# A change to a kernel

A Trainium2 kernel in raw Bass. Each change is traced through the code before it is run; then its result is given, and at the end why.

## The inputs

From the reference program:

~~~python
D_MODEL = 2048
BATCH = 1
SEQ = 256
DEPTH = 1
CHUNK = 64
MIX_WIDTH = D_MODEL
ATT_WIDTH = MIX_WIDTH // 2
HG_WIDTH = MIX_WIDTH - ATT_WIDTH
ATT_HEAD_DIM = 128
ATT_HEADS = ATT_WIDTH // ATT_HEAD_DIM
ATT_LEFT_CHUNKS = 8
ATT_BAND = ATT_LEFT_CHUNKS + 1
MAX_REL = 128
HG_EXPAND = 128
HG_HEADS = HG_WIDTH // HG_EXPAND
HG_KDIM = HG_EXPAND
HG_FDIM = HG_HEADS * HG_KDIM
HG_VDIM = HG_WIDTH // HG_HEADS
IN_SPLITS = (ATT_WIDTH, ATT_WIDTH, ATT_WIDTH, ATT_WIDTH, HG_FDIM, HG_FDIM, HG_WIDTH, HG_WIDTH)
IN_COLS = sum(IN_SPLITS)
EPS = 1e-6
MEM_LEN = 256
D_MIX = D_MODEL
POOL_WIDTH = D_MIX // 4
POOL_WINDOWS = (2, 4, 8, 16)
POOL_GROUPS = len(POOL_WINDOWS)
POOL_GROUP_DIM = POOL_WIDTH // POOL_GROUPS
MLA_V_DIM = 128
MLA_HEADS = (D_MIX // 2) // MLA_V_DIM
MLA_NOPE_DIM = 128
MLA_ROPE_DIM = 64
MLA_QK_DIM = MLA_NOPE_DIM + MLA_ROPE_DIM
Q_LORA_RANK = 512
KV_LORA_RANK = 256
X_HEADS = 4
X_WIDTH = D_MIX // 4
X_HEAD_DIM = X_WIDTH // X_HEADS
D_FF = 5632
CONV_WIDTH = 3
def setup_inputs(seed=0):
    out = dict(first_inputs(seed))
    for name, value in second_inputs(seed + 1).items():
        if name != "x":
            out[name + "_2"] = value
    return out
def setup_inputs(seed=0):
    import zlib
    import numpy as np
    out = dict(_drawn_inputs(seed))
    spreads = {}
    factors = {'b_ada': 5.239,
     'q_norm_g': 8.0,
     'k_norm_g': 8.0,
     'lower_bounds': 2.669,
     'g_mix_2': 6.189,
     'g_q_lat_2': 8.0,
     'g_kv_lat_2': 8.0,
     'g_q_mla_2': 8.0,
     'g_k_mla_2': 8.0,
     'g_mem_2': 8.0,
     'g_q_x_2': 8.0,
     'g_k_x_2': 8.0,
     'g_ffn_2': 4.256,
     'conv_b_2': 27.995}
    for name, (base, spread) in spreads.items():
        noise = np.random.default_rng([zlib.crc32(name.encode()), seed]).standard_normal(out[name].shape)
        drawn = base * np.exp(spread * noise) if base else spread * noise
        out[name] = __import__('jax').numpy.asarray(drawn.astype(out[name].dtype))
    for name, factor in factors.items():
        out[name] = (out[name] * factor).astype(out[name].dtype)
    return out
~~~

## The kernel

This version passes the check below. Parts that the changes do not touch are left out, as marked.

~~~python
from collections import deque
from contextlib import ExitStack
import concourse.bass as bass
import numpy as np
from concourse import mybir
F32 = mybir.dt.float32
F32R = mybir.dt.float32r
U8 = mybir.dt.uint8
ALU = mybir.AluOpType
ACT = mybir.ActivationFunctionType
AX = mybir.AxisListType
P = 128
T = 256
D = 2048
KT = D // P
FF = 5632
FT = FF // P
EPS = 1e-6
NEG = -1e30
HEADS = 8
# ... lines 21 to 28 stand in the diff
    at = 0
    for name, n in sizes:
        table[name] = (at, at + n)
        at += n
    return at
NCST = _layout(CST, [("ident", 128), ("rot", 128), ("causal", 128), ("cos", 256), ("sin", 256),
                     ("reset", 256), ("count", 64)])
NVEC = _layout(VEC, [("norm_g", 16), ("b_ada", 48), ("g_mix", 16), ("g_ffn", 16), ("g_mem", 16),
                     ("conv_w", 132), ("conv_b", 44), ("lb", 16), ("pool_scale", 4), ("g_q_lat", 4),
                     ("g_kv_lat", 2), ("q_norm_g", 1), ("k_norm_g", 1), ("hg_norm_g", 1), ("g_q_x", 1),
                     ("g_k_x", 1), ("gq_nope", 1), ("gq_rope", 1), ("gk_nope", 1), ("gk_rope", 1), ("c", 16)])
LEVELS = [0, 1, 2, 4, 8, 16, 32, 64]
def plan():
    def s_tile(w, cols, kts=KT):
        return [(w, kt, cols) for kt in range(kts)]
    out = []
    def stat(w, c):
        out.append(("s", w, s_tile(w, (c,))))
# ... lines 47 to 52 left out
    keep, out = out, mem
# ... lines 54 to 59 left out
    for kt in range(KT):
        ada(1, kt)
        out.append(("p", (0, kt), s_tile("w_ada", (128 * kt,))))
        if kt in (5, 6, 8, 9, 11, 12, 14, 15):
# ... lines 64 to 83 left out
    for j in range(KT):
        if j in (6, 8, 10, 12):
            ada(2, gates.pop(0))
        t = s_tile("w_out", (128 * j,))
        out.append(("s", "w_out", t[8:] + t[:8]))
    for j in (4, 5, 6, 7, 8, 9):
        stat("w_in_2", 128 * j)
    out.append(("s", "w_in_2", s_tile("w_in_2", (1280, 1280))))
    kv, qu = "w_kv_up_2", "w_q_up_2"
    halves = []
    for g in range(2):
        hs = range(4 * g, 4 * g + 4)
        halves.append([(kv, k, (256 * h,)) for h in hs for k in range(2)])
        halves.append([(kv, k, (256 * h + 128,)) for k in range(2) for h in hs])
        both = [(qu, k, (192 * h,)) for h in hs for k in range(4)]
        halves += [both[:8], both[8:]]
        halves.append([(qu, k, (384 * j + 128, 384 * j + 320)) for j in (2 * g, 2 * g + 1) for k in range(4)])
# ... lines 101 to 116 stand in the diff
    for half in range(2):
        for u in range(FT // 2):
            out.append(("s", "w_down_2", [("w_down_2", 2 * u + k, (1024 * half + 128 * j,))
                                          for k in range(2) for j in range(8)]))
    return out
class Flow:
    def __init__(self, sems):
        self.sems = sems
        self.count = dict.fromkeys(sems, 0)
        self.queue = {e: [] for e in ("pe", "act", "dve", "pool", "sp")}
        self.seen = {e: {} for e in self.queue}
    def waits(self, eng, after):
        need = {}
        stack = list(after)
        while stack:
            x = stack.pop()
            if x is None:
                continue
            if isinstance(x, list):
                stack.extend(x)
            elif x[1] > max(self.seen[eng].get(x[0], 0), need.get(x[0], 0)):
                need[x[0]] = x[1]
# ... lines 139 to 144 stand in the diff
            self.count[eng] += 1
            got = (eng, self.count[eng])
        self.queue[eng].append((w, fn, self.sems[eng] if mark else None, 1))
        return got
    def dma(self, sem, fn, after, eng="sp"):
        w = self.waits(eng, after)
        self.count[sem] += 16
        self.queue[eng].append((w, fn, self.sems[sem], 16))
        return (sem, self.count[sem])
    def now(self):
        return [(e, self.count[e]) for e in ("pe", "act", "dve", "pool") if self.count[e]]
    def emit(self, name, eng):
        for w, fn, sem, by in self.queue[name]:
            for s, v in w:
                eng.wait_ge(self.sems[s], v)
            ins = fn(eng)
            if sem is not None:
                ins.then_inc(sem, by)
class Slots:
    def __init__(self, aps, busy=None):
# ... lines 165 to 176 stand in the diff
        slab = ctx.enter_context(nc.sbuf_tensor("slab", [P, (nc.sbuf_top - at[0]) // 4 - 8], F32))
        def sb(name, shape, dtype=F32, size=4):
            t = nc.alloc_sbuf_tensor_at(name, shape, dtype, offset=at[0])
            at[0] += int(np.prod(shape[1:])) * size
            at[0] += (-at[0]) % 32
            return t
        raw = sb("raw", [P, RAW, 2048])
        wh = sb("wh", [P, WS, HALF], F32R)
        wl = sb("wl", [P, WS, HALF], F32R)
        hA = sb("hA", [P, KT, 512], F32R)
        xs = sb("xs", [P, KT, T])
        cs = sb("cs", [P, NCST])
        vs = sb("vs", [P, NVEC])
        mk = sb("mk", [P, len(LEVELS), P], U8, 1)
        wp = sb("wp", [P, 4, P])
        ones = sb("ones", [P, P])
        cols = sb("cols", [P, 160])
        early = nc.alloc_sbuf_tensor_at("early", [P, 4096], F32, offset=at[0])
        hB = sb("hB", [P, KT, 512], F32R)
# ... lines 196 to 198 left out
        ps = [ctx.enter_context(nc.psum_tensor(f"ps{i}", [P, 512], F32)) for i in range(8)]
        names = ["pe", "act", "dve", "pool", "vec", "const", "xin", "min", "cin", "dtin", "out"] + [f"raw{i}" for i in range(RAW)]
        F = Flow({n: ctx.enter_context(nc.semaphore(f"s_{n}")) for n in names})
        def c_(name):
            a, b = CST[name]
            return cs[:, a:b]
        def v_(name, i=0):
            a, _ = VEC[name]
            return vs[:, a + i:a + i + 1]
        def act(o, i, f, *after, **kw):
            return F.op("act", lambda e: e.activation(o, i, f, **kw), after)
        def tt(o, a, b, op, *after, eng="dve"):
            return F.op(eng, lambda e: e.tensor_tensor(o, a, b, op), after)
        def ts(o, a, s1, s2, op0, op1, *after, eng="dve"):
            if op1 is None:
                return F.op(eng, lambda e: e.tensor_scalar(o, a, s1, None, op0), after)
            return F.op(eng, lambda e: e.tensor_scalar(o, a, s1, s2, op0, op1), after)
        def stt(o, a, s, b, op0, op1, *after):
            return F.op("dve", lambda e: e.scalar_tensor_tensor(out=o, in0=a, scalar=s, in1=b, op0=op0, op1=op1), after)
        def recip(o, a, *after):
            return F.op("dve", lambda e: e.reciprocal(o, a), after)
        def copy(o, a, *after):
            return F.op("dve", lambda e: e.tensor_copy(o, a), after)
        def mm(o, l, r, start, stop, *after, mark=False):
            return F.op("pe", lambda e: e.matmul(o, l, r, start=start, stop=stop), after, mark)
        def tr(o, i, *after, mark=False):
            return F.op("pe", lambda e: e.transpose(o, i, c_("ident")), after, mark)
        bank_free = [[] for _ in range(8)]
        k_vec = F.dma("vec", lambda e: e.dma_start(vs[:], vec), [])
        k_ones = F.op("dve", lambda e: e.memset(ones[:], 1.0), [])
        def carve(at, *shape, of=None):
            n = int(np.prod(shape))
            assert at + n <= (NW if of is None else 4096), (at, n)
            ap = (work if of is None else of)[:, at:at + n]
            if len(shape) == 2:
                ap = ap.rearrange("p (a b) -> p a b", a=shape[0])
            if len(shape) == 3:
                ap = ap.rearrange("p (a b c) -> p a b c", a=shape[0], b=shape[1])
            return ap, at + n
# ... lines 238 to 240 left out
        rm, at0 = carve(at0, T)
        low = at0
        kx, at0 = carve(at0, 4, T)
# ... lines 244 to 247 left out
        def rstd_steps(dst, t1, t2, ss, n, after):
            d = ts(t1, ss, 1.0 / n, EPS, ALU.mult, ALU.add, *after)
            k = act(t2, t1, ACT.Ln, d)
            k = act(dst, t2, ACT.Exp, k, scale=-0.5)
            yield
            k1 = tt(t2, dst, dst, ALU.mult, k)
            k1 = stt(t2, t2, -0.5, t1, ALU.mult, ALU.mult, k1)
            k1 = stt(dst, t2, 1.5, dst, ALU.add, ALU.mult, k1)
            return k1, [d]
        def rstd(dst, t1, t2, ss, n, *after):
            g = rstd_steps(dst, t1, t2, ss, n, after)
            next(g)
            try:
# ... lines 261 to 266 stand in the diff
            return tt(hl[:, kt, T:2 * T], src, hi.bitcast(F32), ALU.subtract, a, *after)
        entries = plan()
        w_at = {}
        for n, e in enumerate(entries):
            w_at[n] = sum(1 for x in entries[:n] if (x[0] == "a") == (e[0] == "a"))
        raw_dma = {}
        def issue(j, *after):
            kind = entries[j][0]
            src = ada[w_at[j]] if kind == "a" else wts[w_at[j]]
            r = j % RAW
            raw_dma[j] = F.dma(f"raw{r}", lambda e: e.dma_start(raw[:, r, :], src), after)
        stream = {"event": 0, "half": 0}
        split_tok = {}
        wslot_busy = [[] for _ in range(WS)]
        events = []
        for n, e in enumerate(entries):
            events += [(n, None)] if e[0] in "ap" else [(n, 0), (n, 1)]
        pend = {}
        def want(half):
            while stream["half"] <= half and stream["event"] < len(events):
# ... lines 287 to 289 left out
                if part is None:
                    take = take_ada if entries[n][0] == "a" else take_shift
# ... lines 292 to 298 left out
                src = raw[:, r, part * HALF:(part + 1) * HALF]
# ... lines 300 to 306 left out
        lanes = [deque() for _ in range(4)]
        turn = [0]
        def step():
            turn[0] = (turn[0] + 1) % 4
            lane = lanes[turn[0]]
            if lane:
                try:
                    next(lane[0])
                except StopIteration:
                    lane.popleft()
        def drain():
            while any(lanes):
                step()
        def wait_lane(s):
            while lanes[s]:
                step()
        gb = [0]
        def gemm_bank():
            b = gb[0]
            gb[0] = (b + 1) % 4
            return b
        done_half = [0]
        ahead = [1]
        pace = [4.0]
# ... lines 331 to 355 left out
        def s_tile(hl, htok, then, order=range(KT)):
            b = gemm_bank()
            order = list(order)
            return s_unit([(b, kt, i == 0, i == KT - 1, (lambda k: then(b, k))) for i, kt in enumerate(order)], hl, htok)
# ... lines 360 to 387 left out
        def evac(b, dst, k, busy, r=None, r_tok=None):
            i, lo, was = ev.take()
            a = act(lo, ps[b][:, T:2 * T], ACT.Copy, k, was)
            v = tt(dst, ps[b][:, 0:T], lo, ALU.add, a, k, busy)
            ev.done(i, v)
            bank_free[b] = [v]
            if r is not None:
                v = tt(dst, dst, r, ALU.mult, v, r_tok)
            return v
# ... lines 397 to 400 left out
        def head(banks, pairs, adds, vals, causal, B, then, *after):
            blocks = [(0, 0), (1, 0), (1, 1)] if causal else [(0, 0), (0, 1), (1, 0), (1, 1)]
            n0 = 1 if causal else 2
            S, X = ps[banks[0]], ps[banks[1]]
            for i, (qt, kt) in enumerate(blocks):
                o = S[:, i * P:(i + 1) * P]
                todo = [(q[:, qt * P:(qt + 1) * P], k[:, kt * P:(kt + 1) * P]) for q, k in pairs]
                todo += [(m, c_("ident")) for m in adds(qt, kt)]
                for j, (l, r) in enumerate(todo):
                    k = mm(o, l, r, j == 0, j == len(todo) - 1, *after, bank_free[banks[0]], B["free"],
                           mark=i == len(blocks) - 1 and j == len(todo) - 1)
            n = len(blocks)
            cut = [(0, n0 * P), (n0 * P, n * P)]
            st = B["st"]
            m = [F.op("dve", (lambda a, b, t: lambda e: e.reduce_max(st[:, t:t + 1], S[:, a:b], AX.X))(a, b, t),
                      [k, B["free"]]) for t, (a, b) in enumerate(cut)]
            g = ts(st[:, 2:4], st[:, 0:2], -1.0, None, ALU.mult, None, m)
            pr = B["p"]
            x = [act(pr[:, a:b], S[:, a:b], ACT.Exp, g, k, B["free"], bias=st[:, 2 + t:3 + t], accum_out=st[:, 4 + t:5 + t])
                 for t, (a, b) in enumerate(cut)]
# ... lines 421 to 427 stand in the diff
                j = blocks.index(blk)
                k = tr(X[:, i * P:(i + 1) * P], pr[:, j * P:(j + 1) * P], y, bank_free[banks[1]], k_const, mark=i == n - 1)
            pt = B["pt"]
            k = act(pt[:, 0:n * P], X[:, 0:n * P], ACT.Copy, k, B["free"])
            bank_free[banks[1]] = [k]
            yield
            v, v_tok = vals
            k1 = mm(S[:, 0:T], v[0], pt[:, 0:T], True, False, k, v_tok, bank_free[banks[0]])
            if causal:
                k1 = mm(S[:, P:T], v[1], pt[:, T:T + P], False, True, mark=True)
            else:
                k1 = mm(S[:, 0:T], v[1], pt[:, T:2 * T], False, True, mark=True)
            used = then(S[:, 0:T], k1)
            bank_free[banks[0]] = used
            B["free"] = used + [k1]
        def head_norm(bank, src, dst, gcol, n, B, scale, *after):
            a = act(B["sq"], src, ACT.Square, *after, B["sqfree"])
            yield
            k = mm(ps[bank][:, 0:T], ones[:], B["sq"], True, True, a, k_ones, bank_free[bank], mark=True)
            r, free = rstd(B["r"], B["t1"], B["t2"], ps[bank][:, 0:T], n, k, B["sqfree"])
            bank_free[bank] = free
            if scale != 1.0:
                r = ts(B["r"], B["r"], scale, None, ALU.mult, None, r)
            v = stt(dst, src, gcol, B["r"], ALU.mult, ALU.mult, r, *after)
            B["sqfree"] = [v]
            B["tok"] = v
        memf, a1 = carve(base, KT, T)
        tA, a1 = carve(a1, 6, T)
        cbt, a1 = carve(a1, D)
        cb_at = a1 - D
        ce, a1 = carve(a1, D)
# ... lines 459 to 464 left out
        k_const = F.dma("const", lambda e: e.dma_start(wp[:], wpool), [], "act")
# ... lines 466 to 471 left out
        sqs = Slots([tA[:, 0, :], tA[:, 1, :], ct[:, 0, :], ct[:, 1, :]])
        def sumsq(bank, src, toks, n):
            for kt in range(n):
                i, sq, was = sqs.take()
# ... lines 476 to 483 left out
        first = {}
        def opening():
# ... lines 486 to 493 left out
            for n in range(0, KT + 2, 2):
                for kt, hi in waiting:
                    htB[kt] = tt(hB[:, kt, T:2 * T], memf[:, kt, :], hB[:, kt, 0:T].bitcast(F32), ALU.subtract, hi)
                waiting = []
                for kt in range(n, min(n + 2, KT)):
                    v = stt(memf[:, kt, :], memf[:, kt, :], v_("g_mem", kt), rmem, ALU.mult, ALU.mult, first["mem"], k_m, k_vec)
                    waiting.append((kt, act(hB[:, kt, 0:T], memf[:, kt, :], ACT.Copy, v)))
# ... lines 501 to 548 left out
        for _ in opener:
# ... lines 550 to 552 left out
        kx_tok = [None] * 4
        vx_tok = []
        def mem_k(j):
            def then(b, k):
                v = evac(b, kx[:, j, :], k, k_mask)
                def task():
                    yield from head_norm(4, kx[:, j, :], kx[:, j, :], v_("g_k_x"), P, BK, 1.0, v)
                    kx_tok[j] = BK["tok"]
                lanes[0].append(task())
# ... lines 562 to 570 left out
        drain()
# ... lines 572 to 584 left out
        k1 = tt(oml, l1, t8, ALU.subtract, k)
        k0 = act(lbc, lbc, ACT.Exp, k0)
        k1 = act(oml, oml, ACT.Exp, k1)
# ... lines 588 to 593 left out
        fence = F.now()
        a1 = 0
        fin_ap, a1 = carve(a1, 2, 512, of=early)
        qin_ap, a1 = carve(a1, 2, 512, of=early)
        zin_ap, a1 = carve(a1, 2, 512, of=early)
        kk_, a1 = carve(a1, 512, of=early)
        E_ap, a1 = carve(a1, 512, of=early)
        a1 = base
        bt, a1 = carve(a1, HEADS, T)
        vin_ap, a1 = carve(a1, 2, 2, 512)
        free_lo = a1
        M_ap, a1 = carve(a1, 2, 512)
        E2_ap, a1 = carve(a1, 512)
        assert a1 <= cb_at, (a1, cb_at)
        a1 = cb_at + D
        free_hi = a1
        AT_ap, a1 = carve(a1, 2, 384)
        dl, a1 = carve(a1, 8)
        free_top = a1
        k_dt = F.dma("dtin", lambda e: e.dma_start(bt, dt), [fence], "pool")
        hs = {"free": list(fence), "sqfree": list(fence)}
# ... lines 615 to 761 left out
            def then(bs, k):
                for t in range(2):
                    a = act(dst[:, t, :], ps[bs[t]][:, :], ACT.Copy, k, busy)
                    bank_free[bs[t]] = [a]
                    toks.append(a)
            return then
        pace[0] = PACE_R
        for pr in range(4):
# ... lines 770 to 784 left out
        sets = []
# ... lines 786 to 808 left out
        def chunk_head(h, s, toks, v, v_tok):
# ... lines 810 to 816 left out
            rt, bank_free[banks[0]] = yield from rstd_steps(r, B["sq"], B["t2"], ps[banks[0]][:, :], P, [k, B["free"]])
# ... lines 818 to 820 left out
            def then(po, k):
                O_tok[h] = copy(O[:, h, :], po, k)
                return [O_tok[h]]
            hv = h % 4
            vals = ([v[:, t, hv * P:(hv + 1) * P] for t in range(2)], v_tok)
# ... lines 826 to 828 left out
        pace[0] = PACE_A
        for g in range(2):
# ... lines 831 to 833 left out
            for h in range(4 * g, 4 * g + 4):
# ... lines 835 to 837 left out
                busy = B["free"] + (hs["free"] if h else [])
                B["free"] = busy
                toks = []
# ... lines 841 to 847 left out
        def gated(h, z, ztok):
# ... lines 849 to 857 left out
            hi = act(hB[:, h, 0:T], o, ACT.Copy, k, k_memdone, hs["free"], O_tok[4], O_tok[5])
            yield
            htC[h] = tt(hB[:, h, T:2 * T], o, hB[:, h, 0:T].bitcast(F32), ALU.subtract, hi)
        assert all(O_tok[0:4])
        for h in range(HEADS):
            s = h % 4
            got = []
            while h >= 4 and htC[h - 4] is None:
                step()
            def then(b, k, z=zt_[s], busy=O_tok[0:4] if h < 4 else [htC[h - 4]], got=got):
                got.append(evac(b, z, k, busy))
            k_hA = s_tile(hA, htA, then)
            lanes[s].append(gated(h, zt_[s], got))
        drain()
        want(done_half[0])
        pace[0] = 4.0
        fence = F.now()
# ... lines 875 to 881 stand in the diff
        yv = Slots([yv_ap[:, i, :] for i in range(2)], fence)
# ... lines 883 to 888 stand in the diff
                    v = evac(b, y, k, was)
                    if scale is None:
# ... lines 891 to 896 stand in the diff
                    ht[j] = split(hl, j, y, g, hfree)
                    yv.done(i, ht[j])
                    xtok[j] = v2
                    def task():
                        yield
                        q = mm(ps[first_bank][:, 0:T], ones[:], sq, j == 0, j == n - 1, a, bank_free[first_bank] if j == 0 else None, mark=True)
                        sqs.done(i2, q)
                        mid["sum"] = q
                        if j == n - 1:
                            r, f0 = rstd(rm, rm2, rm3, ps[first_bank][:, 0:T], D, q, mid["rm"])
                            bank_free[first_bank] = f0
                            mid["r"] = r
                    lanes[0].append(task())
                return then
            return make
        ht2 = [None] * KT
        make = residual(hA, ht2, "g_mix", [k_hA], mod[:, 32:48], 4)
# ... lines 914 to 1000 stand in the diff
                b = gemm_bank()
                for i in range(kts):
                    blocks.append((b, at + i, i == 0, i == kts - 1, (lambda b, then: lambda k: then(b, k))(b, then)))
            return s_half(blocks, hB, htL)
        def keep(dst, toks, i):
# ... lines 1006 to 1011 stand in the diff
            bs = [gemm_bank(), gemm_bank()]
            def vals(bs, k):
                vv_tok.clear()
                for t in range(2):
                    a = act(vv[:, t, :], ps[bs[t]][:, :], ACT.Copy, k, batch["free"])
                    bank_free[bs[t]] = [a]
                    vv_tok.append(a)
# ... lines 1019 to 1157 stand in the diff
        for i in range(2):
            g, a1 = carve(a1, T + 2)
            gp.append(g)
        zs = [F.op("dve", (lambda g: lambda e: e.memset(g[:, 0:2], 0.0))(g), [fence]) for g in gp]
        gs = Slots(gp, [fence, zs])
        hid_tok = [None] * FT
        htF = [None] * (2 * FT)
        ring_busy = [[k_hB] for _ in range(KT)]
        def split_hid(n):
            htF[n] = split(hB, n % KT, hid[:, n % FT, :], hid_tok[n % FT], ring_busy[n % KT])
        def gate_then(j):
            def then(b, k):
                i, g, was = gs.take()
                v = evac(b, g[:, 2:T + 2], k, [was, fence], rm, mid["r"])
                hj = hid[:, j, :]
                k1 = ts(hj, g[:, 2:T + 2], v_("conv_w", 88 + j), v_("conv_b", j), ALU.mult, ALU.add, v, fence)
                k1 = stt(hj, g[:, 1:T + 1], v_("conv_w", 44 + j), hj, ALU.mult, ALU.add, k1)
                k1 = stt(hj, g[:, 0:T], v_("conv_w", j), hj, ALU.mult, ALU.add, k1)
                gs.done(i, k1)
                c = act(hj, hj, ACT.Silu, k1)
                hid_tok[j] = tt(hj, hj, rm, ALU.mult, c, mid["r"])
            return then
        def up_then(j):
            def then(b, k):
                i, lo, was = ev.take()
                a = act(lo, ps[b][:, T:2 * T], ACT.Copy, k, was)
                v = tt(lo, ps[b][:, 0:T], lo, ALU.add, a)
                bank_free[b] = [v]
                hid_tok[j] = tt(hid[:, j, :], hid[:, j, :], lo, ALU.mult, v, hid_tok[j])
                ev.done(i, hid_tok[j])
                if j < KT:
                    split_hid(j)
# ... lines 1190 to 1194 left out
        for part in range(2):
            for u in range(FT // 2):
                for kk in range(2):
# ... lines 1198 to 1203 left out
                    for b in range(8):
                        def then(k, b=b, j=8 * part + b):
                            i, lo, was = ev.take()
                            a = act(lo, ps[b][:, T:2 * T], ACT.Copy, k, was)
                            v = tt(lo, ps[b][:, 0:T], lo, ALU.add, a)
                            bank_free[b] = [v]
                            v = tt(xs[:, j, :], xs[:, j, :], lo, ALU.add, v, xtok[j])
                            ev.done(i, v)
                            F.dma("out", lambda e: e.dma_start(out[j * P:(j + 1) * P, :], xs[:, j, :]), [v])
# ... lines 1213 to 1217 left out
        def _(e):
            F.emit("sp", e)
            e.wait_ge(F.sems["out"], F.count["out"])
# ... lines 1221 to 1239 left out
    rot = np.zeros((P, P), f)
# ... lines 1241 to 1275 left out
        for j, (wn, kt, cols) in enumerate(blocks):
# ... lines 1277 to 1286 left out
    for name, src in (("norm_g", "norm_g"), ("b_ada", "b_ada"), ("g_mix", "g_mix_2"), ("g_ffn", "g_ffn_2"),
                      ("g_mem", "g_mem_2"), ("conv_w", "conv_w_2"), ("conv_b", "conv_b_2"), ("lb", "lower_bounds"),
                      ("pool_scale", "pool_scale_2"), ("g_q_lat", "g_q_lat_2"), ("g_kv_lat", "g_kv_lat_2"),
                      ("q_norm_g", "q_norm_g"), ("k_norm_g", "k_norm_g"), ("hg_norm_g", "hg_norm_g"),
                      ("g_q_x", "g_q_x_2"), ("g_k_x", "g_k_x_2"), ("c", "c")):
        put(name, x[src])
    for n, src in (("q", "g_q_mla_2"), ("k", "g_k_mla_2")):
# ... lines 1294 to 1310 left out
~~~

## The check

Each version is built for the chip and then run in the instruction-level simulator with its race detector on. The run must end, and the outputs must be finite and agree with the reference within bounds. A version can fail by a data race, a semaphore race, a deadlock, NaN or inf, wrong values, a read of memory that it has not written, or a refusal by the build. The simulator fills memory that was never written with NaN and refuses most reads of bytes that still belong to an earlier tile.

## Change 1, to the kernel above

~~~diff
--- before.py
+++ after.py
@@ -21,8 +21,9 @@
 RAW = 4
 HALF = 1024
 WS = 4
+PACE_L = 4.0
 PACE_R = 5.0
-PACE_A = 2.0
+PACE_A = 2.4
 CST = {}
 VEC = {}
 def _layout(table, sizes):
@@ -101,16 +102,21 @@
     def tile_halves(c):
         t = s_tile("w_in_2", (c,))
         return [t[:8], t[8:]]
-    line = halves[:5]
-    for j in range(4):
-        line += tile_halves(1344 + 128 * j)
+    line = tile_halves(1344) + tile_halves(1472) + halves[:5]
+    for c in (1600, 1728, 0):
+        line += tile_halves(c)
     line += halves[5:]
-    for j in range(4):
-        line += tile_halves(128 * j)
+    for c in (128, 256, 384):
+        line += tile_halves(c)
+    tails = []
+    for j in range(KT):
+        t = s_tile("w_o_2", (128 * j,))
+        line.append(t[12:] + t[:4])
+        (tails if j < 4 else line).append(t[4:12])
+        if j == 3:
+            line += tails
     for u in range(0, len(line), 2):
         out.append(("x", "second", line[u] + line[u + 1]))
-    for j in range(KT):
-        out.append(("s", "w_o_2", s_tile("w_o_2", (128 * j,))))
     for j in range(FT):
         stat("w_gate_2", 128 * j)
         stat("w_up_2", 128 * j)
@@ -139,6 +145,8 @@
         self.seen[eng].update(need)
         return list(need.items())
     def op(self, eng, fn, after, mark=True):
+        if eng == "pool" and self.count[eng]:
+            after = [after, (eng, self.count[eng])] if isinstance(after, list) else [list(after), (eng, self.count[eng])]
         w = self.waits(eng, after)
         got = None
         if mark:
@@ -165,12 +173,15 @@
         self.aps = aps
         self.busy = [list(busy or []) for _ in aps]
         self.at = 0
+        self.out = [False] * len(aps)
     def take(self):
         i = self.at
+        self.out[i] = True
         self.at = (i + 1) % len(self.aps)
         return i, self.aps[i], self.busy[i]
     def done(self, i, *toks):
         self.busy[i] = list(toks)
+        self.out[i] = False
 def program(nc, wts, ada, xT, memT, cb, cst, vec, msk, wpool, dt, out):
     with ExitStack() as ctx:
         at = [nc.sbuf_base + (-nc.sbuf_base) % 32]
@@ -261,6 +272,15 @@
                 next(g)
             except StopIteration as e:
                 return e.value
+        def rstd_psum(dst, t1, ss, n, after):
+            d = ts(t1, ss, 1.0 / n, EPS, ALU.mult, ALU.add, *after)
+            k = act(dst, t1, ACT.Ln, d)
+            k = act(dst, dst, ACT.Exp, k, scale=-0.5)
+            yield
+            k1 = tt(ss, dst, dst, ALU.mult, k)
+            k1 = stt(ss, ss, -0.5, t1, ALU.mult, ALU.mult, k1)
+            k1 = stt(dst, ss, 1.5, dst, ALU.add, ALU.mult, k1)
+            return k1, [k1]
         def split(hl, kt, src, *after):
             hi = hl[:, kt, 0:T]
             a = act(hi, src, ACT.Copy, *after)
@@ -421,7 +441,7 @@
             bank_free[banks[0]] = m + x
             yield
             g = recip(st[:, 6:8], st[:, 4:6], x)
-            y = [ts(pr[:, a:b], pr[:, a:b], st[:, 6 + t:7 + t], None, ALU.mult, None, g, x) for t, (a, b) in enumerate(cut)]
+            y = [act(pr[:, a:b], pr[:, a:b], ACT.Copy, g, x, scale=st[:, 6 + t:7 + t]) for t, (a, b) in enumerate(cut)]
             yield
             order = [(0, 0), (1, 0), (1, 1)] if causal else [(0, 0), (1, 0), (0, 1), (1, 1)]
             for i, blk in enumerate(order):
@@ -875,7 +895,9 @@
         a1 = base
         rm2, a1 = carve(a1, T)
         rm3, a1 = carve(a1, T)
+        a2 = a1
         sq2, a1 = carve(a1, 2, T)
+        a1 += 32
         yv_ap, a1 = carve(a1, 2, T)
         mixbase = a1
         sqs = Slots([sq2[:, i, :] for i in range(2)], fence)
@@ -883,6 +905,7 @@
         xtok = [k_x] * KT
         mid = {"rm": list(fence)}
         def residual(hl, ht, gcol, hfree, scale, first_bank, n=KT):
+            mid.pop("r", None)
             def make(j):
                 def then(b, k):
                     i, y, was = yv.take()
@@ -891,6 +914,8 @@
                         v2 = tt(xs[:, j, :], xs[:, j, :], y, ALU.add, v, xtok[j])
                     else:
                         v2 = stt(xs[:, j, :], y, scale[:, j:j + 1], xs[:, j, :], ALU.mult, ALU.add, v, xtok[j], gate_tok[j])
+                    while sqs.out[sqs.at]:
+                        step()
                     i2, sq, was2 = sqs.take()
                     a = act(sq, xs[:, j, :], ACT.Square, v2, was2)
                     g = ts(y, xs[:, j, :], v_(gcol, j), None, ALU.mult, None, v2, k_const)
@@ -914,87 +939,92 @@
         late = list(range(8, 16)) + list(range(8))
         for j in range(KT):
             k_hB = s_tile(hB, htC, make(j), late)
-        drain()
+        def rms():
+            while "r" not in mid:
+                step()
+            return mid["r"]
         fence = F.now()
+        mq = [rm2, rm3]
         a1 = mixbase
         zz, a1 = carve(a1, 6, T)
-        zq, zkv = zz[:, 0:4, :], zz[:, 4:6, :]
-        qr_ = zz[:, 0:2, :]
-        E1, a1 = carve(a1, 2, T)
+        kn, qr_ = zz[:, 0:4, :], zz[:, 4:6, :]
         krr, a1 = carve(a1, T)
         krp, a1 = carve(a1, T)
-        kn, a1 = carve(a1, 4, T)
+        qn_, a1 = carve(a1, 4, T)
         vv, a1 = carve(a1, 2, 512)
-        qn_, a1 = carve(a1, 4, T)
+        for _ in range(2):
+            m, a1 = carve(a1, T)
+            mq.append(m)
         sets = []
-        for s in range(2):
+        for s in range(4):
             B = {}
-            B["p"], a1 = carve(a1, 512)
-            B["pt"], a1 = carve(a1, 512)
-            B["st"] = cols[:, 80 + 8 * s:88 + 8 * s]
+            B["sq"], a1 = carve(a1, 512)
+            B["r"], a1 = carve(a1, 512)
+            B["p"], B["pt"] = B["sq"], B["r"]
+            B["st"] = cols[:, 120 + 8 * s:128 + 8 * s]
             B["free"] = list(fence)
-            B["mqfree"] = list(fence)
-            B["mq"], a1 = carve(a1, T)
             sets.append(B)
-        pz, a1 = carve(a1, 16 + T)
-        pd, a1 = carve(a1, 16 + T)
-        extra = [[zz[:, 2, :], zz[:, 3, :], zz[:, 4, :]], [zz[:, 5, :], E1[:, 0, :], E1[:, 1, :]]]
-        lat_tok = {}
-        def lat(name, j, dst):
-            def then(b, k):
-                lat_tok[(name, j)] = evac(b, dst, k, fence, rm, mid["r"])
-            return then
-        for j in range(4):
-            s_tile(hA, ht2, lat("q", j, zq[:, j, :]))
-        for j in range(2):
-            s_tile(hA, ht2, lat("kv", j, zkv[:, j, :]))
+        pz, _ = carve(a2, 16 + T)
+        pd, _ = carve(a2 + 16 + T, 16 + T)
+        gqn, gqr, gqx = (cols[:, 113 + i:114 + i] for i in range(3))
+        k_gains = [ts(gqn, v_("gq_nope"), 192 ** -0.5, None, ALU.mult, None, k_const),
+                   ts(gqr, v_("gq_rope"), 192 ** -0.5, None, ALU.mult, None, k_const),
+                   ts(gqx, v_("g_q_x"), P ** -0.5, None, ALU.mult, None, k_const)]
         htL = [None] * KT
-        def latent_norm(src, toks, n, gname, at, bank):
-            for j in range(n):
-                i, sq, was = sqs.take()
-                a = act(sq, src[:, j, :], ACT.Square, toks[j], was)
-                k = mm(ps[bank][:, 0:T], ones[:], sq, j == 0, j == n - 1, a, bank_free[bank] if j == 0 else None, mark=True)
-                sqs.done(i, k)
-            B = sets[bank % 2]
-            r0 = B["p"][:, 0:T]
-            r1 = B["p"][:, T:512]
-            r2 = B["pt"][:, 0:T]
-            r, f0 = rstd(r0, r1, r2, ps[bank][:, 0:T], n * P, k, B["free"])
-            bank_free[bank] = f0
-            for j in range(n):
-                g = stt(src[:, j, :], src[:, j, :], v_(gname, j), r0, ALU.mult, ALU.mult, r, toks[j])
-                htL[at + j] = split(hB, at + j, src[:, j, :], g, k_hB)
-            B["free"] = [htL[at + n - 1]]
-            return
-            yield
-        lanes[0].append(latent_norm(zq, [lat_tok[("q", j)] for j in range(4)], 4, "g_q_lat", 8, 4))
-        lanes[0].append(latent_norm(zkv, [lat_tok[("kv", j)] for j in range(2)], 2, "g_kv_lat", 0, 5))
+        lat_sum = {}
+        def latent(name, first, n, gname, at, s):
+            B = sets[s]
+            bank = 4 + s
+            toks = []
+            def make(j):
+                def then(b, k):
+                    z = zz[:, first + j, :]
+                    v = evac(b, z, k, fence, rm, rms())
+                    toks.append(v)
+                    while sqs.out[sqs.at]:
+                        step()
+                    i, sq, was = sqs.take()
+                    a = act(sq, z, ACT.Square, v, was)
+                    def task():
+                        yield
+                        q = mm(ps[bank][:, 0:T], ones[:], sq, j == 0, j == n - 1, a, bank_free[bank] if j == 0 else None, mark=True)
+                        sqs.done(i, q)
+                        if j < n - 1:
+                            return
+                        r = B["r"][:, 0:T]
+                        rt, bank_free[bank] = yield from rstd_psum(r, B["sq"][:, 0:T], ps[bank][:, 0:T], n * P, [q, B["free"]])
+                        for x in range(n):
+                            zx = zz[:, first + x, :]
+                            g = stt(zx, zx, v_(gname, x), r, ALU.mult, ALU.mult, rt, toks[x])
+                            htL[at + x] = split(hB, at + x, zx, g, k_hB)
+                        B["free"] = [htL[at + n - 1]]
+                    lanes[s].append(task())
+                return then
+            return [make(j) for j in range(n)]
+        for then in latent("q", 0, 4, "g_q_lat", 8, 1) + latent("kv", 4, 2, "g_kv_lat", 0, 2):
+            s_tile(hA, ht2, then)
         kr_tok = {}
         def kr_then(b, k):
-            v = evac(b, krr, k, fence, rm, mid["r"])
+            v = evac(b, krr, k, fence, rm, rms())
             def task():
+                B = sets[3]
                 g = ts(krp, krr, v_("gk_rope"), None, ALU.mult, None, v, fence)
-                s = act(krr, krr, ACT.Square, g)
-                kr_tok["sq"] = s
-                k1 = mm(ps[6][:, 0:T], c_("rot"), krp, True, True, g, bank_free[6], k_const, mark=True)
-                B = sets[1]
-                t = B["pt"][:, 0:T]
-                u = tt(t, ps[6][:, 0:T], c_("sin"), ALU.mult, k1, B["free"])
+                kr_tok["sq"] = act(krr, krr, ACT.Square, g)
+                yield
+                k1 = mm(ps[7][:, 0:T], c_("rot"), krp, True, True, g, bank_free[7], k_const, mark=True)
+                t = B["sq"][:, 0:T]
+                u = tt(t, ps[7][:, 0:T], c_("sin"), ALU.mult, k1, B["free"])
                 w = tt(krp, krp, c_("cos"), ALU.mult, k1)
                 kr_tok["rope"] = tt(krp, krp, t, ALU.add, u, w)
-                bank_free[6] = [u]
+                bank_free[7] = [u]
                 B["free"] = [kr_tok["rope"]]
-                return
-                yield
-            lanes[1].append(task())
+            lanes[3].append(task())
         s_tile(hA, ht2, kr_then)
-        drain()
-        lat_free = F.now()
         kn_tok = [None] * HEADS
         qn_tok = [None] * HEADS
         qr_tok = [None] * 4
         vv_tok = []
-        batch = {"free": list(lat_free)}
+        batch = {}
         def many(at, kts, thens):
             blocks = []
             for then in thens:
@@ -1006,6 +1036,8 @@
             def then(b, k):
                 toks[i] = evac(b, dst, k, batch["free"])
             return then
+        htD = [None] * KT
+        kl = {}
         def up(g):
             hs = range(4 * g, 4 * g + 4)
             many(0, 2, [keep(kn[:, h % 4, :], kn_tok, h) for h in hs])
@@ -1019,139 +1051,140 @@
             m_half([(bs, k, k == 0, k == 1, (lambda k: vals(bs, k))) for k in range(2)], hB, htL)
             many(8, 4, [keep(qn_[:, h % 4, :], qn_tok, h) for h in hs[:2]])
             many(8, 4, [keep(qn_[:, h % 4, :], qn_tok, h) for h in hs[2:]])
-            return many(8, 4, [keep(qr_[:, j % 2, :], qr_tok, j) for j in (2 * g, 2 * g + 1)])
-        htD = [None] * KT
-        kl = {}
-        def latent_head(h, s):
+            kl["tok"] = many(8, 4, [keep(qr_[:, j % 2, :], qr_tok, j) for j in (2 * g, 2 * g + 1)])
+            for h in hs:
+                lanes[h % 4].append(latent_head(h, h % 4, list(vv_tok)))
+        def split_out(n, po, k, *after):
+            hi = act(hB[:, n, 0:T], po, ACT.Copy, k, *after)
+            htD[n] = tt(hB[:, n, T:2 * T], po, hB[:, n, 0:T].bitcast(F32), ALU.subtract, hi)
+            return [htD[n]]
+        def latent_head(h, s, vt):
             B = sets[s]
-            E = extra[s]
-            banks = (4 + 2 * s, 5 + 2 * s)
-            b0, b1 = banks
+            bank = 4 + s
+            pb = ps[bank]
             half = slice(64 * (h % 2), 64 * (h % 2) + 64)
             j = h // 2
-            sq, r, t1 = E
-            vt = list(vv_tok)
-            t2 = B["p"][:, 0:T]
-            sqr = B["p"][:, T:512]
-            free = B["free"] + lat_free
-            a = act(sq, qn_[:, h % 4, :], ACT.Square, qn_tok[h], free)
-            c = act(sqr[half, :], qr_[half, j % 2, :], ACT.Square, qr_tok[j], free)
-            g = ts(qr_[half, j % 2, :], qr_[half, j % 2, :], vs[half, VEC["gq_rope"][0]:VEC["gq_rope"][0] + 1], None, ALU.mult, None, c, qr_tok[j])
-            yield
-            mm(ps[b0][:, 0:T], ones[:], sq, True, False, a, bank_free[b0])
-            k = mm(ps[b0][:, 0:T], ones[half, :], sqr[half, :], False, True, c, mark=True)
-            k1 = mm(ps[b1][:, 0:T], cs[half, CST["rot"][0]:CST["rot"][1]], qr_[half, j % 2, :], True, True, g, bank_free[b1], mark=True)
-            rt, f0 = rstd(r, t1, t2, ps[b0][:, 0:T], 192, k, free)
-            bank_free[b0] = f0
-            rt = ts(r, r, 192 ** -0.5, None, ALU.mult, None, rt)
-            qt = stt(qn_[:, h % 4, :], qn_[:, h % 4, :], v_("gq_nope"), r, ALU.mult, ALU.mult, rt, a)
-            t = B["pt"][:, 0:T]
-            u = tt(t[half, :], ps[b1][half, 0:T], cs[half, CST["sin"][0]:CST["sin"][1]], ALU.mult, k1, free)
-            bank_free[b1] = [u]
-            w = tt(qr_[half, j % 2, :], qr_[half, j % 2, :], cs[half, CST["cos"][0]:CST["cos"][1]], ALU.mult, k1)
-            w = tt(qr_[half, j % 2, :], qr_[half, j % 2, :], t[half, :], ALU.add, u, w)
-            w = tt(qr_[half, j % 2, :], qr_[half, j % 2, :], r[half, :], ALU.mult, w, rt)
-            a = act(sq, kn[:, h % 4, :], ACT.Square, kn_tok[h], k)
-            yield
-            mm(ps[b0][:, 0:T], ones[:], sq, True, False, a, bank_free[b0])
-            k = mm(ps[b0][:, 0:T], ones[half, :], krr[half, :], False, True, kr_tok["sq"], mark=True)
-            rt, f0 = rstd(r, t1, t2, ps[b0][:, 0:T], 192, k, w, qt)
-            bank_free[b0] = f0
-            kt_ = stt(kn[:, h % 4, :], kn[:, h % 4, :], v_("gk_nope"), r, ALU.mult, ALU.mult, rt, a)
-            kr = t1
-            w2 = tt(kr[half, :], krp[half, :], r[half, :], ALU.mult, rt, kr_tok["rope"])
-            yield
-            o = sq
-            def then(po, k):
-                g = copy(o, po, k, kt_)
-                htD[4 + h] = split(hB, 4 + h, o, g, kl["tok"])
-                return [g, htD[4 + h]]
+            q, k_, qr = qn_[:, h % 4, :], kn[:, h % 4, :], qr_[half, j % 2, :]
+            sq, r = B["sq"], B["r"]
+            sqr, t = r[half, 0:T], r[half, T:512]
+            free = B["free"]
+            a = [act(sq[:, 0:T], q, ACT.Square, qn_tok[h], free), act(sq[:, T:512], k_, ACT.Square, kn_tok[h], free)]
+            c = act(sqr, qr, ACT.Square, qr_tok[j], free)
+            g = act(qr, qr, ACT.Copy, c, k_gains, scale=gqr[half, :])
+            yield
+            k1 = mm(pb[:, 0:T], cs[half, CST["rot"][0]:CST["rot"][1]], qr, True, True, g, bank_free[bank], mark=True)
+            u = tt(t, pb[half, 0:T], cs[half, CST["sin"][0]:CST["sin"][1]], ALU.mult, k1, free)
+            w = tt(qr, qr, cs[half, CST["cos"][0]:CST["cos"][1]], ALU.mult, k1, g, eng="pool")
+            w = tt(qr, qr, t, ALU.add, u, w, eng="pool")
+            bank_free[bank] = [u]
+            yield
+            mm(pb[:, :], ones[:], sq, True, False, a, bank_free[bank])
+            mm(pb[:, 0:T], ones[half, :], sqr, False, False, c)
+            k = mm(pb[:, T:512], ones[half, :], krr[half, :], False, True, kr_tok["sq"], mark=True)
+            rt, bank_free[bank] = yield from rstd_psum(r, sq, pb[:, :], 192, [k, w])
+            qt = stt(q, q, gqn, r[:, 0:T], ALU.mult, ALU.mult, rt, a, k_gains)
+            kt_ = stt(k_, k_, v_("gk_nope"), r[:, T:512], ALU.mult, ALU.mult, rt, a)
+            w = tt(qr, qr, r[half, 0:T], ALU.mult, w, rt, eng="pool")
+            kr = sq[half, 0:T]
+            w2 = tt(kr, krp[half, :], r[half, T:512], ALU.mult, rt, kr_tok["rope"], eng="pool")
+            yield
             vals = ([vv[:, t, (h % 4) * P:(h % 4 + 1) * P] for t in range(2)], vt)
-            B["free"] = [kt_, w2, w, u]
-            yield from head(banks, [(qn_[:, h % 4, :], kn[:, h % 4, :]), (qr_[half, j % 2, :], kr[half, :])],
-                            lambda a, b: [c_("causal")] if a == b else [], vals, True, B, then, qt, w, kt_, w2, k_const)
+            B["free"] = [kt_, w2, w, qt]
+            yield from head((bank, bank), [(q, k_), (qr, kr)], lambda a, b: [c_("causal")] if a == b else [], vals, True, B,
+                            lambda po, k: split_out(4 + h, po, k, kl["tok"]), qt, w, kt_, w2, k_const)
         def cross_head(h, s, src, tok):
             B = sets[s]
-            E = extra[s]
-            X = {"sq": E[0], "r": E[1], "t1": E[2], "t2": B["p"][:, 0:T], "sqfree": B["free"] + lat_free, "tok": None}
-            banks = (4 + 2 * s, 5 + 2 * s)
-            yield from head_norm(banks[0], src, src, v_("g_q_x"), P, X, P ** -0.5, tok)
-            qt = X["tok"]
-            yield
-            o = E[0]
-            def then(po, k):
-                g = copy(o, po, k, qt)
-                htD[12 + h] = split(hB, 12 + h, o, g, k_hB)
-                return [g, htD[12 + h]]
+            bank = 4 + s
+            yield
+            a = act(B["sq"][:, 0:T], src, ACT.Square, tok, B["free"])
+            yield
+            k = mm(ps[bank][:, 0:T], ones[:], B["sq"][:, 0:T], True, True, a, bank_free[bank], mark=True)
+            r = B["r"][:, 0:T]
+            rt, bank_free[bank] = yield from rstd_psum(r, B["sq"][:, 0:T], ps[bank][:, 0:T], P, [k, B["free"]])
+            qt = stt(src, src, gqx, r, ALU.mult, ALU.mult, rt, tok, k_gains)
+            yield
             vals = ([vx[:, t, h * P:(h + 1) * P] for t in range(2)], vx_tok)
             B["free"] = B["free"] + [qt]
-            yield from head(banks, [(src, kx[:, h, :])], lambda a, b: [], vals, False, B, then, qt, kx_tok[h], k_const)
-            B["mqfree"] = list(B["free"])
-        kl["tok"] = None
-        k_up0 = up(0)
-        kl["tok"] = k_up0
-        for h in range(4):
-            lanes[h % 2].append(latent_head(h, h % 2))
-        for j in range(4):
-            def then(b, k, j=j):
-                s = j % 2
-                if j >= 2:
-                    wait_lane(s)
-                tok = evac(b, sets[s]["mq"], k, sets[s]["mqfree"], rm, mid["r"])
-                lanes[s].append(cross_head(j, s, sets[s]["mq"], tok))
+            yield from head((bank, bank), [(src, kx[:, h, :])], lambda a, b: [], vals, False, B,
+                            lambda po, k: split_out(12 + h, po, k, k_hB), qt, kx_tok[h], k_const)
+        def memory_tile(j, s):
+            def then(b, k):
+                lanes[s].append(cross_head(j, s, mq[j], evac(b, mq[j], k, [fence, rms()], rm, rms())))
             s_tile(hA, ht2, then)
-        drain()
-        batch["free"] = F.now()
-        kl["tok"] = up(1)
-        for h in range(4, 8):
-            lanes[h % 2].append(latent_head(h, h % 2))
-        pl = {"free": list(fence)}
-        z0 = F.op("dve", lambda e: e.memset(pz[:, 0:16], 0.0), [fence])
-        z1 = F.op("dve", lambda e: e.memset(pd[:, 0:16], 0.0), [fence])
+        pl = {"free": [], "first": None}
         pools = []
         def pool_then(g):
             def then(b, k):
                 win = (2, 4, 8, 16)[g]
+                if pl["first"] is None:
+                    over = [fence, htL]
+                    pl["first"] = [F.op("pool", (lambda x: lambda e: e.memset(x[:, 0:16], 0.0))(x), over) for x in (pz, pd)]
+                z1 = pl["first"]
                 i, keep_z, was = yv.take()
-                v = evac(b, keep_z, k, was, rm, mid["r"])
-                v = copy(pz[:, 16:16 + T], keep_z, v, pl["free"], z0)
+                v = evac(b, keep_z, k, was, rm, rms())
+                v = copy(pz[:, 16:16 + T], keep_z, v, pl["free"], z1, htL)
                 src, dst, w = pz, pd, 1
                 while w < win:
-                    v = tt(dst[:, 16:16 + T], src[:, 16:16 + T], src[:, 16 - w:16 + T - w], ALU.add, v, z1, pl["free"])
+                    v = tt(dst[:, 16:16 + T], src[:, 16:16 + T], src[:, 16 - w:16 + T - w], ALU.add, v, z1, pl["free"], eng="pool")
                     src, dst, w = dst, src, 2 * w
-                c = ts(dst[:, 16:16 + T], src[:, 16:16 + T], 1.0 / win, None, ALU.mult, None, v)
+                c = ts(dst[:, 16:16 + T], src[:, 16:16 + T], 1.0 / win, None, ALU.mult, None, v, eng="pool")
                 cc = cs[:, CST["count"][0] + 16 * g:CST["count"][0] + 16 * g + 16]
-                c = tt(dst[:, 16:32], dst[:, 16:32], cc, ALU.mult, c)
-                c = tt(keep_z, dst[:, 16:16 + T], keep_z, ALU.subtract, c)
+                c = tt(dst[:, 16:32], dst[:, 16:32], cc, ALU.mult, c, eng="pool")
+                c = tt(keep_z, dst[:, 16:16 + T], keep_z, ALU.subtract, c, eng="pool")
                 pl["free"] = [c]
-                def task():
+                def finish():
                     b2 = gemm_bank()
                     q = mm(ps[b2][:, 0:T], wp[:, g, :], keep_z, True, True, c, bank_free[b2], mark=True)
                     o = ts(keep_z, ps[b2][:, 0:T], v_("pool_scale", g), None, ALU.mult, None, q)
                     bank_free[b2] = [o]
                     htD[g] = split(hB, g, keep_z, o, kl["tok"])
                     yv.done(i, htD[g])
-                    return
-                    yield
-                pools.append(task())
-                if g >= 1:
-                    for _ in pools.pop(0):
-                        pass
+                pools.append(finish)
             return then
-        for g in range(4):
-            k_hA = s_tile(hA, ht2, pool_then(g))
-        while pools:
-            for _ in pools.pop(0):
-                pass
-        drain()
+        def pool_tile(g):
+            return s_tile(hA, ht2, pool_then(g))
+        pace[0] = PACE_L
+        memory_tile(0, 0)
+        memory_tile(1, 3)
+        while any(htL[i] is None for i in (0, 1, 8, 9, 10, 11)):
+            step()
+        batch["free"] = [fence, htL]
+        up(0)
+        memory_tile(2, 1)
+        memory_tile(3, 2)
+        pool_tile(0)
+        while any(htD[4 + h] is None for h in range(4)):
+            step()
+        batch["free"] = F.now()
+        up(1)
+        pools.pop(0)()
+        for g in range(1, 4):
+            k_hA = pool_tile(g)
+            if g > 1:
+                pools.pop(0)()
+        pools.pop(0)()
         want(done_half[0])
+        while any(htD[12 + j] is None for j in range(4)):
+            step()
         fence = F.now()
         mid["rm"] = list(fence)
         ht3 = [None] * KT
         make = residual(hA, ht3, "g_ffn", [k_hA], None, 5)
+        heads_first = [12, 13, 14, 15, 0, 1, 2, 3]
+        banks = [gemm_bank() for _ in range(4)]
+        for j in range(4):
+            s_half([(banks[j], kt, i == 0, False, None) for i, kt in enumerate(heads_first)], hB, htD)
+        while any(x is None for x in htD):
+            step()
+        yv.busy = [x + F.now() for x in yv.busy]
+        sqs.busy = [x + F.now() for x in sqs.busy]
+        pace[0] = 4.0
         for j in range(KT):
-            k_hB = s_tile(hB, htD, make(j))
-        drain()
+            b, then = (banks[j], make(j)) if j < 4 else (gemm_bank(), make(j))
+            if j >= 4:
+                s_half([(b, kt, i == 0, False, None) for i, kt in enumerate(heads_first)], hB, htD)
+            k_hB = s_half([(b, kt, False, kt == 11, (lambda b, then: lambda k: then(b, k))(b, then)) for kt in range(4, 12)], hB, htD)
+        rms()
         fence = F.now()
         hid, a1 = carve(low, FT, T)
         gp = []
~~~

### Trace

1. Hunks in order.
- Constants: `PACE_L`, `PACE_A`.
- `plan()`: reorders the `x` halves of `w_in_2` and moves `w_o_2` in.
- `Flow.op`: each pool op waits for the previous pool op.
- `Slots`: gains `out`.
- `rstd_psum`: uses its PSUM input as scratch.
- `head`: normalises `pr` on ScalarE.
- Layout: `a2`, 32 spare floats, `yv_ap` moved.
- `residual`: pops `mid["r"]` and steps until a `sqs` slot is free.
- Second mixer: four sets (`p`/`pt` alias `sq`/`r`), banks 4..7, `mq`, `pz`/`pd` over `sq2`, gains in `cols` 113..115, `st` in 120..151, pooling on GpSimd, drains replaced by targeted loops, and `w_o_2` split with heads first.

2. Does the stream order match consumption? The plan gives 1344, 1472, `halves[:5]`, 1600, 1728, 0, `halves[5:]`, 128, 256, 384. The code runs `memory_tile(0)`, `(1)`, `up(0)`, `memory_tile(2)`, `(3)`, `pool_tile(0)`, `up(1)`, `pool_tile(1..3)`, which is the same order. For w_o, j=0..3 append kts 12..15,0..3, then four tails of kts 4..11. The code issues `heads_first` four times, then `range(4, 12)` for j=0..3, and from j=4 on alternates both halves. The count is 4+5+6+5+6+32 = 58, even, so pairing is whole. They match.

3. Space above `mixbase`. Old: 1536+512+512+1024+1024+1024+2560+544 = 8736 floats. New: 1536+512+1024+1024+512+4096 = 8704, plus the 32 before `yv_ap`, also 8736. `pz`/`pd` need 544 floats from `a2`, and `sq2` plus 32 is 544. The fit is exact.

4. `Flow.op` for pool: `after` is a tuple from the helpers or a list from the memset. Both become a list that `waits` can unroll. The token is a pool count already emitted, so it cannot wait on the future. The Trainium skill's GPSIMD page says consecutive Pool instructions do not order the cores; this wait covers that.

5. `rstd_psum`: `d` reads `ss` and writes `t1`; Ln and Exp write `dst`; `tt(ss, dst, dst)` has two SBUF inputs; `stt(ss, ss, -0.5, t1)` has one PSUM input; the last has one PSUM input. The skill's PSUM page allows one PSUM tensor input on VectorE, and fp32 writes are legal. The result is dst(1.5 − 0.5·dst²·t1), the earlier refinement. Only DVE touches the bank here.

6. Can pending residual tasks clash with the early `fence = F.now()`? They use `sq2`, `rm`, `rm2`, `rm3` and bank 4. The latents use `zz`, and their evacuation first calls `rms()`, which steps lane 0 until j=15 has set `mid["r"]`. `mq[0]` is `rm2`, written with busy `[fence, rms()]`; that token follows every read of `rm2`/`rm3`. Closed.

7. Latents: make(0)..make(3) share two `sqs` slots. A third take steps until `out` is false, and the task in lane 1 issues the matmul and calls `done`. No lane generator calls `step`, so there is no re-entry. The last task normalises `zz` and writes `htL` 8..11 (q) and 0..1 (kv). `up(0)` starts only when all six exist, with `batch["free"] = [fence, htL]`, so `kn` and `qr_` over `zz` are ordered.

8. Is `kr_tok["sq"]` set when a head reads it? The kr task sits in lane 3, needs two turns, and was appended before two memory tiles. Heads are appended after `up(0)` and read it on their third turn. Round robin gives lane 3 at least two turns by then. Closed.

9. `latent_head`, h=0: set 0, bank 4. Squares go to `sq` 0..511 and `sqr` to r[0:64, 0:256]; the sine product goes to r[0:64, 256:512]. The rot matmul's reader `u` becomes `bank_free`, and the sum matmul waits on it. The start covers 512 columns; the two half additions then accumulate on their 256. `rstd_psum` waits `[k, w]`, so `sqr` and `t` are read before Ln overwrites `r`. `kr` is sq[0:64, 0:256], written on pool after `rt`.

10. Does `p` over `sq` destroy `kr`? Exp into `pr` waits `k`, the last score matmul. `pt` over `r` waits transposes and `B["free"] = [kt_, w2, w, qt]`, all readers of `r`. With S and X in one bank, transposes wait `bank_free = m + x`, and the value matmul waits the `pt` copy. For the cross head, n=4 fills all 512 columns under the same waits. Closed. The in-place Copy waits `g, x` and has a [P,1] scale, which ScalarE takes as a pointer operand.

11. `split_out`: ScalarE reads `po`, then DVE reads it after that token, so no two engines overlap on the bank. Slots 4..7 wait `kl["tok"]` of `up(0)`; 8..11 are written only by heads 4..7, with `up(1)`'s token; 12..15 wait `k_hB`. Slots 0..3 come from `finish`, run after `up(1)`, so the kv latents have been read. `up(1)` overwrites `kn`, `qn_`, `vv` after `F.now()` taken once htD[4..7] exist.

12. Pooling, g=0 then g=3: memsets of `pz`/`pd` wait `[fence, htL]`; `htL` follows the last matmul that reads `sq2`. Window 2 does one add, window 16 four, the largest shift 8 staying inside the 16 zero columns. All pool operands are SBUF. `yv` slots: g=2 retakes g=0's, already finished; g=3 retakes g=1's, finished by the pop at g=2. Four pops for four tiles.

13. Tail: second sums use bank 5 from lane 0. All `htD` are set first, so lane 1's last use is in `bank_free[5]`. `sqs.busy` and `yv.busy` get `F.now()`, covering `pz`/`pd`. Banks 0..3 stay open while lanes use only 4..7, and `finish` has no call left. Splits into `hA` wait `k_hA` of the last pool tile. `rms()` then waits for the new `r`, popped before, and the fence precedes `hid`.

14. Does `cols` 113..151 collide with live data? `k_gains` waits only `k_const`; the owners of those columns are in lines left out. All printed uses are disjoint: 113, 114, 115, then 120..151 of 160. How `s_half` handles a `None` callback with stop False is also left out; `s_tile` hands a callback to every block yet means it only for stop.

15. Gains: `gqn`, `gqr` carry 192^-0.5 and `gqx` P^-0.5; squares are taken before `gqr` is applied, so the norms are unchanged.

16. No fault follows from the printed lines. The riskiest new access is Exp writing `pr` over `kr` in `sq`, closed by its wait on `k`. Residual risk lies in unseen `cols` users and `s_half`. The forecast is a pass.

Verdict before the run: it passes the check (chance of passing: 77 in 100).

### Result

The version passed the check.

## Why change 1 passed

A near version failed with a data race:

~~~text
RaceCondition: Single-core race (core 0)
WRITE(work_62) without proper synchronization with prior op READ(work_62) which is PE instruction #4171, but this WRITE is only synchronized with PE instructions through #4168.
Prior Instruction I-12781 :  PE Matmult wait:S[s_act]>=798 out=[dt.float32@ps5_set:[[512, 128], [1, 256]]] in=[dt.float32@work_62_set+3840:[[13700, 128], [1, 256]], dt.float32@ones_58_set:[[128, 128], [1, 128]]] start_tensor_calc=False stop_tensor_calc=False tile_size=(128, 128) tile_position=(0, 0)  update:S[s_pe]++1
[cut]
~~~

From that version to this one:

~~~diff
--- before.py
+++ after.py
@@ -174,10 +174,13 @@
         self.busy = [list(busy or []) for _ in aps]
         self.at = 0
+        self.out = [False] * len(aps)
     def take(self):
         i = self.at
+        self.out[i] = True
         self.at = (i + 1) % len(self.aps)
         return i, self.aps[i], self.busy[i]
     def done(self, i, *toks):
         self.busy[i] = list(toks)
+        self.out[i] = False
 def program(nc, wts, ada, xT, memT, cb, cst, vec, msk, wpool, dt, out):
     with ExitStack() as ctx:
@@ -912,4 +915,6 @@
                     else:
                         v2 = stt(xs[:, j, :], y, scale[:, j:j + 1], xs[:, j, :], ALU.mult, ALU.add, v, xtok[j], gate_tok[j])
+                    while sqs.out[sqs.at]:
+                        step()
                     i2, sq, was2 = sqs.take()
                     a = act(sq, xs[:, j, :], ACT.Square, v2, was2)
@@ -977,4 +982,6 @@
                     v = evac(b, z, k, fence, rm, rms())
                     toks.append(v)
+                    while sqs.out[sqs.at]:
+                        step()
                     i, sq, was = sqs.take()
                     a = act(sq, z, ACT.Square, v, was)
~~~

The scratch tiles behind `sqs` are the weak place. `take()` hands out slot i with `self.busy[i]`, but the token of the matmul that reads the tile is stored only when a lane task reaches `sqs.done(...)`. With two slots, a third `take()` made before the first task has run returns the older token, so the new `act(sq, ..., ACT.Square, ...)` does not wait for the matmul still to read that tile.

The near run shows this. A matmul against `ones`, writing ps5 with start and stop both False, reads `work_62` as instruction #4171, while a later WRITE is ordered only through PE #4168. Bank 5 and the two flags fit a middle tile of the q latents (`bank = 4 + s`, s=1) or of the second residual (`first_bank` 5). The first residual uses bank 4. The cut message does not name the writer; a Square into a reused slot is likely.

The added lines, `self.out` and `while sqs.out[sqs.at]: step()`, run the lanes until `done` has stored that matmul's token, so the Square waits for it. The rule is in the code (`take` returns whatever is recorded) and in the message: a write must be ordered after the earlier read. The earlier kernel's `latent_norm` called `take` and `done` in one loop pass. Its residual had no guard, and the pacing lines behind it are left out.

On a chip. No chip run of this version is shown, and a pass in the simulator leaves that open.

The trace in hindsight. The forecast was right. Step 7 had the mechanism of the guard: a third take "steps until `out` is false", after which `done` has recorded the matmul. It applied this to the latents only. The same guard in `residual` was listed in step 1 and never tested, and step 16 named `pr` over `kr` as the riskiest access instead of the slot reuse.

The recount gives 8736 floats on both sides and 58 half entries.

Step 14 rested on left-out lines, the other users of `cols` and the handling of `None` in `s_half`; the pass settles both for the simulator.

To carry over. When a slot's release token is recorded by a deferred task, check for each `take()` that the previous holder's `done` has already run when the code is built, above all where an added `yield` or a removed `drain()` lets tasks lag behind.
